# A change to a kernel

A Trainium2 kernel in raw Bass. Each change is traced through the code before it is run; then its result is given, and at the end why.

## The inputs

From the reference program:

~~~python
D_MODEL = 1024
BATCH = 1
SEQ = 1024
DEPTH = 4
DEC_BATCH = 1
DEC_SEQ = 32
PAST_LEN = 512
CHUNK = 64
N_MIXERS = 3
Q_BLOCK = 128
EPS = 1e-6
NEG = -1e30
MIX_W = D_MODEL
MEM_TOKENS = 256
MEM_HEADS = 4
MEM_HEAD_DIM = 64
MEM_W = MEM_HEADS * MEM_HEAD_DIM
BRANCH_W = MIX_W - MEM_W
GATE_W = MIX_W
A_HEADS = 12
A_HEAD_DIM = 64
A_BAND_CHUNKS = 8
A_PAST_ROWS = A_BAND_CHUNKS * CHUNK
A_REL_CLIP = 128
B_HEADS = 6
B_HEAD_DIM = 64
B_V_DIM = 2 * B_HEAD_DIM
C_HEADS = 12
C_NOPE = 64
C_ROPE = 32
C_V = 64
C_Q_LORA = 384
C_KV_LORA = 256
ROPE_BASE = 10000.0
N_A = (DEPTH + 2) // 3
N_B = (DEPTH + 1) // 3
N_C = DEPTH // 3
IN_A = 3 * A_HEADS * A_HEAD_DIM + MEM_W + GATE_W
IN_B = 2 * B_HEADS * 2 * B_HEAD_DIM + B_HEADS * B_V_DIM + MEM_W + GATE_W
IN_C = C_Q_LORA + C_KV_LORA + C_ROPE + MEM_W + GATE_W
kernel_name = "hybrid_chunk_stream_encoder_step"
~~~

The reference program's inputs, by name, type and shape:

~~~text
x_prompt: float32 [1, 1024, 1024]
x_sample: float32 [1, 32, 1024]
cache_a_k: float32 [2, 1, 512, 12, 64]
cache_a_v: float32 [2, 1, 512, 12, 64]
cache_b_k: float32 [1, 1, 512, 6, 2, 64]
cache_b_v: float32 [1, 1, 512, 6, 128]
cache_c_lat: float32 [1, 1, 512, 256]
cache_c_rope: float32 [1, 1, 512, 32]
cache_mem_k: float32 [4, 1, 256, 4, 64]
cache_mem_v: float32 [4, 1, 256, 4, 64]
mem_prompt: float32 [1, 256, 1024]
norm_g: float32 [4, 1024]
final_g: float32 [1024]
mem_norm_g: float32 [4, 1024]
w_mem_kv: float32 [4, 1024, 512]
w_out: float32 [4, 1024, 1024]
w_in_a: float32 [2, 1024, 3584]
rel_bias_a: float32 [2, 257, 12]
w_in_b: float32 [1, 1024, 3584]
lambda_b: float32 [1, 4, 64]
subln_g_b: float32 [1, 128]
w_in_c: float32 [1, 1024, 1952]
q_norm_g_c: float32 [1, 384]
kv_norm_g_c: float32 [1, 256]
w_uq_c: float32 [1, 384, 1152]
w_ukv_c: float32 [1, 256, 1536]
~~~

## The kernel

This version passes the check below. Parts that the changes do not touch are left out, as marked.

~~~python
import math
from contextlib import ExitStack
import numpy as np
import concourse.bass as bass
from concourse import mybir
F32 = mybir.dt.float32
F32R = mybir.dt.float32r
ALU = mybir.AluOpType
ACT = mybir.ActivationFunctionType
D = 1024
KT = D // 128
SEQ, DEC, PAST = 1024, 32, 512
TOK = SEQ + DEC
KEYS = TOK + PAST
MEMT = 256
CHUNK_TOK = TOK // 3
CHUNK_KEY = KEYS // 4
DEPTH, CHUNK = 4, 64
BAND = 640
EPS = 1e-6
NEG = -1e30
Q_LORA, KV_LORA, ROPE = 384, 256, 32
SCALE_64 = 64.0 ** -0.5
SCALE_C = 96.0 ** -0.5
KINDS = "ABCA"
LAM_INIT = 0.8 - 0.6 * math.exp(-0.3 * 1)
PASSES = ((0, 0), (0, 1), (1, 0))
G_NORM, G_FINAL, G_MEM, G_SUB, G_Q, G_KV = 0, 32, 40, 72, 73, 76
N_GAINS = 78
class Step:
    def __init__(self, head, tile, which, q0, rows, segs, bias0):
        self.head, self.tile, self.which = head, tile, which
        self.q0, self.rows, self.segs, self.bias0 = q0, rows, segs, bias0
        self.width = segs[-1][1] + segs[-1][2]
class Group:
    def __init__(self, head, parity, steps, chunks, q0, qn):
        self.head, self.parity, self.steps = head, parity, steps
        self.chunks, self.q0, self.qn = chunks, q0, qn
def key_segments(first, count):
    return [(first + a, a, min(512, count - a)) for a in range(0, count, 512)]
# ... lines 41 to 78 left out
GROUPS = {k: groups_of(k) for k in "ABCM"}
V_CHUNKS = {
# ... lines 81 to 101 left out
def token_chunks(total, size):
    return [(a, min(size, total - a)) for a in range(0, total, size)]
JOB_PROJ = {
# ... lines 105 to 109 left out
QKV = [(KT, token_chunks(TOK, CHUNK_TOK))] * 3
SIDE_PROJ = {"A": QKV, "B": QKV, "M": QKV,
             "C": [(3, token_chunks(TOK, CHUNK_TOK)), (3, token_chunks(TOK, TOK // 4))]
             + [(2, token_chunks(KEYS, CHUNK_KEY))] * 2}
N_SPLITS = {"A": 3, "B": 3, "C": 4, "M": 2}
EARLY = {"A": 0, "B": 0, "C": 0, "M": 2}
def side_chunks(kind, h, last=False):
    if last:
        return []
    listed = [(t, c) for t, (_, chunks) in enumerate(SIDE_PROJ[kind]) for c in range(len(chunks))]
    n, early = len(GROUPS[kind]), EARLY[kind]
    listed = listed[early:]
    first, last = -(-len(listed) * h // n), -(-len(listed) * (h + 1) // n)
    return [(t, c, early + first + i) for i, (t, c) in enumerate(listed[first:last])]
def side_slots(kind, h, last=False):
    n, listed = len(GROUPS[kind][h].chunks), side_chunks(kind, h, last)
    slots, out = list(range(n)), [[] for _ in range(n)]
    for i, chunk in enumerate(listed):
        own = slots[len(slots) * i // len(listed):len(slots) * (i + 1) // len(listed)]
        own = own or [slots[len(slots) * i // len(listed)]]
        for part, c in enumerate(own):
            out[c].append((*chunk, part, len(own)))
    return out
def output_bank(kind, h):
    return 0 if SIDE_PROJ[kind] else h % 2
def job_counts(kind):
    groups = GROUPS[kind]
    proj = sum(len(c) for _, c in JOB_PROJ[kind])
    att = sum(len(g.chunks) for g in groups)
    v = len(V_CHUNKS[kind])
    steps = sum(len(g.steps) for g in groups)
    proj += sum(len(c) for _, c in SIDE_PROJ[kind])
    c = dict(w=len(JOB_PROJ[kind]) + len(SIDE_PROJ[kind]), acc_ready=proj, acc_read_act=proj,
             acc_read_dve=len(groups), opnd_hi_made=N_SPLITS[kind],
             opnd_lo_made=N_SPLITS[kind], turned_ready=v + att, turned_hi_made=v + att, turned_lo_made=v + att, pv_done=att,
             scores_ready=steps, scores_biased=steps, exps_ready=steps, recips_ready=steps,
             probs_ready=sum(1 + (g.qn > DEC) for g in groups))
    if kind in "AB":
        c.update(kcache_loaded=16, vcache_loaded=16, bias_loaded=16, bias_masked=1, k_stored=16, v_stored=16)
    if kind == "M":
        c.update(kcache_loaded=32, vcache_loaded=32)
    if kind == "B":
        c.update(acc_read_act=proj + 3, acc_read_dve=len(groups) + 1, squares_ready=1, squares_summed=1, rstd_ready=1, recips_ready=steps + 1,
                 lambda_recips_ready=steps // 2)
    if kind == "C":
        c.update(rotated=4)
    return c
def encoder(nc, x_in, mem_in, w8, wc_q, wc_kv, gains_in, lambda_in, rel_in, kcache, vcache, lat_cache,
# ... lines 158 to 161 left out
    def sbuf(name, free, dtype=F32, at=None):
        size = 4 * int(np.prod(free))
        where = place[0] if at is None else at
        if at is None:
            place[0] += -(-size // 32) * 32
        return nc.alloc_sbuf_tensor_at(name, [128, *free], dtype, offset=where)
    h_at = place[0]
    h_flat = sbuf("h_split", [2 * KT * TOK], F32R)
    y_sb = sbuf("y_sb", [KT, TOK])
# ... lines 171 to 177 left out
    v_sp = sbuf("v_split", [2, 13, 128], F32R)
# ... lines 179 to 181 left out
    v_cache = sbuf("v_cache", [4, 128])
    prob = sbuf("prob", [5632])
    qo_at = place[0]
    qo_sp = sbuf("q_odd_split", [2, TOK], F32R)
    q_raw = sbuf("q_raw", [TOK], at=qo_at)
    rope_at = place[0]
    rope_sb = sbuf("rope_sb", [TOK])
    o_tmp = sbuf("o_tmp", [TOK], at=rope_at)
    pt = sbuf("pt_split", [2, 2, 512], F32R)
    bias = sbuf("bias", [2 * BAND])
# ... lines 192 to 194 left out
    slopes = sbuf("slopes", [6])
# ... lines 196 to 200 left out
    neg_lam, eps_sb, sub_gain = small[:, 0:1], small[:, 1:2], small[:, 2:3]
    h_v = h_flat[:, :].rearrange("p (s k t) -> p s k t", s=2, k=KT)
    memh_v = h_flat[:, :].rearrange("p (s f) -> p s f", s=2)
    lat_v = h_flat[:, 0:4 * KEYS].rearrange("p (s k t) -> p s k t", s=2, k=2)
    cq_at = 4 * KEYS
    cq_v = h_flat[:, cq_at:cq_at + 6 * TOK].rearrange("p (s k t) -> p s k t", s=2, k=3)
    ko_at = cq_at + 6 * TOK
    ko_v = h_flat[:, ko_at:ko_at + 2 * KEYS].rearrange("p (s t) -> p s t", s=2)
    qe_raw = sbuf("q_even_raw", [TOK], F32, at=h_at + 4 * (ko_at + 2 * KEYS))
    pairs = lambda x: x.rearrange("p (a b) -> p a b", a=2)
    qe_v, rope_v = pairs(qe_raw[:, :]), pairs(rope_sb[:, :])
    qo_v = w_rest[:, 4:6, Q_LORA:Q_LORA + TOK // 2]
    rot_v = w_rest[:, 0:2, Q_LORA:Q_LORA + TOK // 2]
    ko_raw = w_rest[:, 0:4, Q_LORA:Q_LORA + CHUNK_KEY]
    y_flat = y_sb[:, :, :].rearrange("p k t -> p (k t)")
    mem_x = y_flat[:, 0:KT * MEMT].rearrange("p (k t) -> p k t", k=KT)
    mem_kv = prob[:, TOK:TOK + 16 * MEMT].rearrange("p (n t) -> p n t", n=16)
    rstd = prob[:, 0:TOK]
    o_squares = prob[:, TOK:2 * TOK]
    s_ps = [ctx.enter_context(nc.psum_tensor(f"scores{i}", [128, 1024], F32)) for i in range(2)]
    t_ps = [ctx.enter_context(nc.psum_tensor(f"turned{i}", [128, 512], F32)) for i in range(2)]
    acc = [ctx.enter_context(nc.psum_tensor(f"acc{i}", [128, 512], F32)) for i in range(2)]
    head_banks = [acc[0], acc[1], t_ps[0]]
    pair_banks = [s_ps[i // 2][:, 512 * (i % 2):512 * (i % 2) + 512] for i in range(4)] + [t[:, :] for t in t_ps]
    def sem(name):
        return ctx.enter_context(nc.semaphore(name))
    consts_loaded = sem("consts_loaded")
    consts_set = sem("consts_set")
    w_loaded = [sem(f"w_loaded{i}") for i in range(2)]
    whi_made, wlo_made = sem("whi_made"), sem("wlo_made")
    acc_ready = sem("acc_ready")
    acc_read_act = sem("acc_read_act")
    acc_read_dve = sem("acc_read_dve")
    opnd_hi_made = sem("opnd_hi_made")
    opnd_lo_made = sem("opnd_lo_made")
# ... lines 236 to 244 left out
    recips_ready = sem("recips_ready")
    lambda_recips_ready = sem("lambda_recips_ready")
    kcache_loaded = sem("kcache_loaded")
    vcache_loaded = sem("vcache_loaded")
    bias_loaded = sem("bias_loaded")
    bias_masked = sem("bias_masked")
    k_stored, v_stored = sem("k_stored"), sem("v_stored")
    squares_ready = sem("squares_ready")
# ... lines 253 to 267 left out
    def settle(eng):
        eng.sem_inc(settled, 1)
    def advance(m, counts, times=1):
        for k, v in counts.items():
            m[k] = m[k] + v * times
    def at_iteration(m, counts, it):
        return {k: (v + it * counts[k] if counts.get(k) else v) for k, v in m.items()}
    def norm_counts(tiles, chunks, steps, split=True, store=False):
        c = dict(squares_ready=tiles, squares_summed=tiles, acc_read_act=chunks, rstd_ready=1, normed=steps)
        if split:
            c.update(normed_hi=steps, normed_lo=steps)
        if store:
            c.update(normed_stored0=8 * steps, normed_stored1=8 * steps)
        return c
    MEM_PROJ = dict(w=16, acc_ready=16, acc_read_act=16, memkv_stored=16, squares_ready=8, squares_added=7,
                    squares_summed=1)
    GATE = dict(w=2, acc_ready=6, acc_read_act=6)
    LATENTS = dict(w=6, acc_ready=18, acc_read_act=18, kcache_loaded=48, bias_loaded=16, opnd_hi_made=1, opnd_lo_made=1)
    KEY_ROPE = dict(rotated=2, k_stored=16, opnd_hi_made=4)
    QKV_FIRST = dict(w=3, acc_ready=9, acc_read_act=9, opnd_hi_made=2, opnd_lo_made=2, kcache_loaded=16,
                     vcache_loaded=16)
    QKV_FIRST_C = dict(w=4, acc_ready=15, acc_read_act=15, opnd_hi_made=4, opnd_lo_made=4, rotated=4)
    OUT = dict(squares_ready=8, squares_added=6, squares_summed=2, w=8, acc_ready=24, acc_read_dve=24, normed_hi=8, normed=8, x_stored=16 * 8)
    def job_start(m, kind, pair):
        m = dict(m)
        advance(m, QKV_FIRST_C if kind == "C" else QKV_FIRST)
        return at_iteration(m, job_counts(kind), pair)
    def double(c):
        return {k: 2 * v for k, v in c.items()}
    COUNTED = (
# ... lines 298 to 303 left out
    def fresh():
        m = {k: 0 for k in COUNTED}
        m["x_loaded"] = 16
        return m
    def course(m):
        w8_at = 0
        def give(name, counts, times=1, **more):
            start = dict(m)
            advance(m, counts, times)
            return name, start, dict(counts=counts, **more)
# ... lines 314 to 317 left out
        for layer, kind in enumerate(KINDS):
# ... lines 319 to 339 left out
    COURSE = list(course(final_counts))
    LAST_W8 = w8.shape[0]
    def phases():
        return COURSE
# ... lines 344 to 365 left out
    def norm_slot(what, n):
        if what == "mem":
            return raw[n % 2][:, MEMT * (n // 2 % 4):MEMT * (n // 2 % 4) + MEMT], 8
        return raw[n % 2][:, 0:TOK], 2
    def prob_at(group, step):
        if step.which:
            at = 3584 + 1024 * step.tile
        else:
            at = (768 if group.parity == 0 else 1024) * step.tile + 1536 * group.parity
        return at
    @block.sync
    def _(sp):
# ... lines 378 to 384 left out
        def weight(n, r, src, width, slot=None):
            slot = r % 2 if slot is None else slot
            sp.wait_ge(wlo_made, n + r - 1)
            sp.dma_start(w_raw[:, slot, 0:width], src).then_inc(w_loaded[slot], 16)
        def w8_tile(index):
            return w8[index].rearrange("(o p) f -> (o p) f", o=1)
        def first_gates(w, index):
            for r in range(2):
                weight(w, r, w8[index + r], KT * 128)
        for name, m, o in phases():
# ... lines 395 to 490 left out
            elif name == "out":
                layer = o["layer"]
                for r in range(2):
                    if r == 0 and KINDS[layer] == "C":
                        sp.wait_ge(opnd_lo_made, m["opnd_lo_made"])
                    if r or KINDS[layer] == "C":
                        weight(m["w"], r, w8[o["w8"] + r], KT * 128)
                src = x_in if layer == 0 else x_scr[layer - 1]
                sp.wait_ge(x_stored, m["x_stored"])
                for f in range(KT):
                    sp.wait_ge(normed, m["normed"] + f + 1)
                    sp.dma_start(y_sb[:, f, :], src[:, f, :]).then_inc(xt_in[f], 16)
                def store(f):
                    if layer < DEPTH - 1:
                        sp.wait_ge(acc_read_dve, m["acc_read_dve"] + 3 * (f + 1))
                        sp.dma_start(x_scr[layer][:, f, :], y_sb[:, f, :]).then_inc(x_stored, 16)
                for f in range(KT):
                    if f + 2 < KT:
# ... lines 509 to 519 left out
    def _(act):
        def split_weight(m, r, wide, end):
            w = m["w"]
            act.wait_ge(w_loaded[r % 2], 8 * w + 16 * (r // 2 + 1))
            act.wait_ge(acc_ready, m["acc_ready"] + end)
            act.activation(w_hi[:, r % 2, 0:wide], w_raw[:, r % 2, 0:wide], ACT.Copy).then_inc(whi_made, 1)
        def norm(m, what, layer=0, summed=False):
# ... lines 527 to 529 left out
            act.wait_ge(x_loaded, m["x_loaded"])
            act.wait_ge(acc_read_dve, m["acc_read_dve"])
            act.wait_ge(acc_read_act, m["acc_read_act"])
            act.wait_ge(k_stored, m["k_stored"])
# ... lines 534 to 537 left out
            for k, tile in enumerate(tiles):
                if k >= 2:
                    act.wait_ge(squares_summed, m["squares_summed"] + k - 1)
                n = sum(c for _, c in chunks)
                act.activation(raw[k % 2][:, 0:n], tile, ACT.Square).then_inc(squares_ready, 1)
            act.wait_ge(squares_summed, m["squares_summed"] + len(tiles))
            root(m, chunks, width, pair_banks)
# ... lines 545 to 548 left out
        def root(m, chunks, width, banks, first=0):
            for c, (a, n) in enumerate(chunks):
                act.activation(rstd[:, a:a + n], banks[c][:, 0:n], ACT.Ln, scale=1.0 / width,
                               bias=eps_sb).then_inc(acc_read_act, 1)
            n = sum(c for _, c in chunks)
            act.wait_ge(acc_read_act, m["acc_read_act"] + first + len(chunks))
            act.activation(rstd[:, 0:n], rstd[:, 0:n], ACT.Exp, scale=-0.5).then_inc(rstd_ready, 1)
        def transposed_v(m, kind):
            for v, chunk in enumerate(V_CHUNKS[kind]):
                act.wait_ge(turned_ready, m["turned_ready"] + v + 1)
                act.wait_ge(pv_done, m["pv_done"])
                rows, n = chunk[0][2], len(chunk)
                act.activation(v_sp[0:rows, 0, chunk[0][0]:chunk[0][0] + n, :],
                               t_ps[v % 2][0:rows, 0:128 * n].rearrange("p (n d) -> p n d", d=128),
                               ACT.Copy).then_inc(turned_hi_made, 1)
# ... lines 564 to 579 left out
        def job(m, kind, r0, it, next_wide, side_out=None, last=False):
            groups, proj, side = GROUPS[kind], JOB_PROJ[kind], [] if last else SIDE_PROJ[kind]
            if proj:
                act.wait_ge(acc_read_dve, m["acc_read_dve"])
                act.wait_ge(k_stored, m["k_stored"])
                act.wait_ge(v_stored, m["v_stored"])
# ... lines 586 to 603 left out
                    act.wait_ge(acc_ready, m["acc_ready"] + done + i + 1)
                    act.activation(side_out(0, a, n), acc[(done + i) % 2][:, 0:n], ACT.Copy).then_inc(acc_read_act, 1)
                transposed_v(m, kind)
            nv = len(V_CHUNKS[kind])
            s = 0
            a_i = 0
            def exponentials(steps, g):
                nonlocal s
                for step in steps:
                    act.wait_ge(scores_biased, m["scores_biased"] + s + 1)
                    at = prob_at(g, step)
                    p = prob[0:step.rows, at:at + step.width]
                    act.activation(p, p, ACT.Exp, scale=-1.0, bias=stat[0:step.rows, s % 8:s % 8 + 1],
                                   accum_out=stat[0:step.rows, 8 + s % 8:9 + s % 8]).then_inc(exps_ready, 1)
                    s += 1
            exponentials(groups[0].steps, groups[0])
            if not proj:
                transposed_v(m, kind)
            if side:
                split_weight(wm, r0 + len(proj) + 1, 128 * side[1][0], done)
            for h, g in enumerate(groups):
                for c, chunk in enumerate(g.chunks):
                    act.wait_ge(turned_ready, m["turned_ready"] + nv + a_i + 1)
                    act.wait_ge(pv_done, m["pv_done"] + max(a_i - 1, 0))
                    rects = rectangles(g, chunk)
                    for i, (rows, c0, n) in enumerate(rects):
                        ins = act.activation(pt[0:rows, a_i % 2, 0, c0:c0 + n],
                                             t_ps[(nv + a_i) % 2][0:rows, c0:c0 + n], ACT.Copy)
                    ins.then_inc(turned_hi_made, 1)
                    a_i += 1
                    if h + 1 < len(groups):
# ... lines 635 to 639 left out
                    for t, sc, i, part, parts in side_slots(kind, h, last)[c]:
# ... lines 641 to 644 left out
                        if kind == "C" and t != 1 and sc == 0:
                            act.wait_ge(opnd_lo_made, m["opnd_lo_made"])
                        if kind in "AB" and sc == 0:
                            if t == 0:
                                act.wait_ge(opnd_lo_made, m["opnd_lo_made"])
                            elif t == 1:
                                act.wait_ge(k_stored, m["k_stored"] + 16)
                            else:
                                act.wait_ge(v_stored, m["v_stored"] + 16)
                        if kind == "M":
                            act.activation(side_out(t, a, n), acc[1][:, 0:n], ACT.Copy).then_inc(acc_read_act, 1)
                        else:
                            q_k_v_out(kind, t, a, n, acc[1])
                        if sc == len(side[t][1]) - 1 and t + 1 < len(side):
                            wide = 128 * side[t + 2][0] if t + 2 < len(side) else next_wide
                            if wide:
                                split_weight(wm, r0 + len(proj) + t + 2, wide, done + i + 1)
                if h == 1 and next_wide and proj and not side:
                    split_weight(wm, r0 + len(proj), next_wide, ends[-2])
            if kind == "B":
                act.wait_ge(acc_read_dve, m["acc_read_dve"] + len(groups))
                act.activation(o_squares, o_tmp[:, 0:TOK], ACT.Square).then_inc(squares_ready, 1)
                act.wait_ge(squares_summed, m["squares_summed"] + 1)
                root(m, token_chunks(TOK, CHUNK_TOK), 128, head_banks,
                     first=sum(len(chunks) for _, chunks in proj + side))
        act.wait_ge(consts_set, 3)
        act.activation(small[:, 5:7], small[:, 3:5], ACT.Exp).then_inc(consts_set, 1)
        split_weight(fresh(), 0, KT * 128, 0)
        for name, m, o in phases():
            if name == "norm":
                norm(m, o["what"], o.get("layer", 0), o.get("summed", False))
            elif name == "mem":
                def pair_of(mi, first=0):
                    for r in range(2):
                        split_weight(dict(mi), r + 1, KT * 128, r)
                        act.wait_ge(acc_ready, mi["acc_ready"] + r + 1)
                        yield r
# ... lines 682 to 687 left out
            elif name == "gate":
                act.wait_ge(x_stored, m["x_stored"])
                split_weight(m, 2, KT * 128, 3)
                for i in range(6):
                    a, n = token_chunks(TOK, CHUNK_TOK)[i % 3]
                    act.wait_ge(acc_ready, m["acc_ready"] + i + 1)
                    act.activation(y_sb[:, 6 + i // 3, a:a + n], pair_banks[i][:, 0:n], ACT.Silu).then_inc(acc_read_act, 1)
            elif name == "memory_jobs":
                per = job_counts("M")
# ... lines 697 to 700 left out
                for t in range(6):
                    act.activation(y_sb[:, t, :], y_sb[:, t, :], ACT.Silu).then_inc(gates_ready, 1)
            elif name == "latents":
                act.wait_ge(acc_read_dve, m["acc_read_dve"])
                for t in range(6):
                    if t < 5:
# ... lines 707 to 711 left out
            elif name == "jobs":
                kind = o["kind"]
                per = job_counts(kind)
                act.wait_ge(acc_read_dve, m["acc_read_dve"])
                act.wait_ge(k_stored, m["k_stored"])
                side = SIDE_PROJ[kind]
# ... lines 718 to 736 left out
            elif name == "out":
                act.wait_ge(acc_read_dve, m["acc_read_dve"])
                split_weight(m, 1, KT * 128, 0)
                for k in range(KT):
                    act.activation(h_v[:, 0, k, :], y_sb[:, k, :], ACT.Copy).then_inc(normed_hi, 1)
                act.wait_ge(k_stored, m["k_stored"])
                act.wait_ge(v_stored, m["v_stored"])
                act.wait_ge(normed_stored[0], m["normed_stored0"])
                act.wait_ge(normed_stored[1], m["normed_stored1"])
                def square(f):
                    act.wait_ge(acc_read_dve, m["acc_read_dve"] + 3 * (f + 1))
                    if f >= 2:
                        act.wait_ge(squares_added, m["squares_added"] + f - 1)
                    act.activation(raw[min(f, 1)][:, 0:TOK], y_sb[:, f, :], ACT.Square).then_inc(squares_ready, 1)
                for f in range(1, KT):
                    if o["w8"] + f + 1 < LAST_W8:
# ... lines 753 to 758 left out
    def _(dve):
        def normalise(m, what, layer=0):
            _, _, _, steps = norm_plan(what, layer)
            dve.wait_ge(rstd_ready, m["rstd_ready"] + 1)
            for n, (tile, g, hi, _, store) in enumerate(steps):
                w = tile.shape[-1]
                slot, slots = norm_slot(what, n)
                if n >= slots and hi is not None:
                    dve.wait_ge(normed_lo, m["normed_lo"] + n - slots + 1)
                if n >= 2 and store is not None:
                    dve.wait_ge(normed_stored[n % 2], m[f"normed_stored{n % 2}"] + 16 * (n // 2))
                dve.scalar_tensor_tensor(out=slot, in0=tile, scalar=gains[:, g:g + 1],
                                         in1=rstd[:, 0:w], op0=ALU.mult, op1=ALU.mult).then_inc(normed, 1)
        def rotate(own, src, dst, tmp):
            dve.tensor_tensor(tmp[64:96], src[96:128], rope_v[96:128], ALU.mult)
            dve.tensor_tensor(dst[64:96], src[64:96], rope_v[64:96], ALU.mult).then_inc(rotated, 1)
            dve.wait_ge(rotated, own + 1)
            dve.tensor_tensor(dst[64:96], dst[64:96], tmp[64:96], ALU.add).then_inc(rotated, 1)
            dve.wait_ge(rotated, own + 2)
        def q_of_c(head, own, steps=(0, 1, 2, 3)):
            x, split = (qo_v, qo_sp) if head else (qe_v, q_sp)
            if 0 in steps:
                dve.tensor_tensor(rot_v[64:96], x[96:128], rope_v[96:128], ALU.mult)
            if 1 in steps:
                dve.tensor_tensor(x[64:96], x[64:96], rope_v[64:96], ALU.mult).then_inc(rotated, 1)
            if 2 in steps:
                dve.wait_ge(rotated, own + 1)
                dve.tensor_tensor(x[64:96], x[64:96], rot_v[64:96], ALU.add).then_inc(rotated, 1)
            if 3 in steps:
                dve.wait_ge(rotated, own + 2)
                dve.tensor_copy(pairs(split[0:96, 0, :]), x[0:96]).then_inc(opnd_hi_made, 1)
        def keys_of_c(head):
            if head:
                dve.tensor_copy(ko_v[0:64, 0, :].rearrange("p (c n) -> p c n", c=4), ko_raw[0:64]).then_inc(opnd_hi_made, 1)
            else:
                dve.tensor_copy(k_sp[0:64, 0, :], raw[1][0:64, :]).then_inc(opnd_hi_made, 1)
        def transposed_v(m, kind):
            for v, chunk in enumerate(V_CHUNKS[kind]):
                dve.wait_ge(turned_hi_made, m["turned_hi_made"] + v + 1)
                rows, n, vt = chunk[0][2], len(chunk), chunk[0][0]
                dve.tensor_tensor(v_sp[0:rows, 1, vt:vt + n, :],
                                  t_ps[v % 2][0:rows, 0:128 * n].rearrange("p (n d) -> p n d", d=128),
                                  v_sp[0:rows, 0, vt:vt + n, :].bitcast(F32), ALU.subtract).then_inc(turned_lo_made, 1)
        def q_of_ab():
            dve.tensor_copy(q_sp[:, 0, :], q_raw[:, 0:TOK]).then_inc(opnd_hi_made, 1)
        def k_of_ab(cached_k):
            dve.wait_ge(kcache_loaded, cached_k)
            dve.tensor_copy(k_sp[:, 0, :], raw[1][:, 0:KEYS]).then_inc(opnd_hi_made, 1)
        def job(m, kind, tile, last=False):
            groups = GROUPS[kind]
            nv = len(V_CHUNKS[kind])
            r_own = m["recips_ready"]
            if kind == "M":
                dve.wait_ge(acc_read_act, m["acc_read_act"] + 3)
                dve.tensor_copy(q_sp[:, 0, :], raw[0][:, 0:TOK]).then_inc(opnd_hi_made, 1)
                dve.wait_ge(kcache_loaded, m["kcache_loaded"] + 32)
                dve.tensor_copy(k_sp[:, 0, 0:2 * MEMT], raw[1][:, 0:2 * MEMT]).then_inc(opnd_hi_made, 1)
            elif kind in "AB":
                dve.wait_ge(vcache_loaded, m["vcache_loaded"])
                dve.tensor_copy(v_sp[:, 0, 8:12, :], v_cache[:, :, :]).then_inc(opnd_hi_made, 1)
            if kind == "M":
                transposed_v(m, kind)
            if kind == "A":
                dve.wait_ge(bias_loaded, m["bias_loaded"] + 16)
                both = bias[:, :].rearrange("p (h k) -> p h k", h=2)
                dve.memset(both[64:128, :, 0:CHUNK], NEG)
                dve.memset(both[0:64, :, BAND - CHUNK:BAND], NEG).then_inc(bias_masked, 1)
            if kind == "B":
                dve.wait_ge(bias_loaded, m["bias_loaded"] + 16)
                dve.tensor_scalar(bias[:, 0:1024], bias[:, 0:1024], slopes[:, bass.ds(tile, 1)], None,
                                  ALU.mult).then_inc(bias_masked, 1)
            if kind in "AB":
                dve.wait_ge(bias_masked, m["bias_masked"] + 1)
            else:
                dve.wait_ge(bias_loaded, m["bias_loaded"])
            ends, total = [], 0
            for g in groups:
                total += len(g.chunks)
                ends.append(total)
            s = 0
            normed = 0
            p_done = 0
            def minima(h, g, steps):
                nonlocal s
                for step in steps:
                    dve.wait_ge(scores_ready, m["scores_ready"] + s + 1)
# ... lines 845 to 858 left out
            def probabilities(g):
                nonlocal normed, p_done
                count = 2 if kind == "B" else 1
                for first in range(0, len(g.steps), count):
# ... lines 863 to 865 left out
                    for i, step in enumerate(steps):
                        n = normed + i
                        dve.wait_ge(exps_ready, m["exps_ready"] + n + 1)
                        cols.append(stat[0:rows, 16 + n % 8:17 + n % 8])
                        dve.reciprocal(cols[i], stat[0:rows, 8 + n % 8:9 + n % 8]).then_inc(recips_ready, 1)
                    at = prob_at(g, steps[0])
                    p = prob[0:rows, at:at + width]
                    if kind == "B":
                        dve.wait_ge(recips_ready, r_own + normed + count)
                        dve.tensor_scalar(p, p, cols[0], None, ALU.mult)
                        lamr = stat[0:rows, 24 + first // 2:25 + first // 2]
                        dve.tensor_scalar(lamr, cols[1], neg_lam[0:rows, :], None, ALU.mult).then_inc(lambda_recips_ready, 1)
                        b_count[0] = b_count[0] + 1
                        dve.wait_ge(lambda_recips_ready, m["lambda_recips_ready"] + b_count[0])
                        at1 = prob_at(g, steps[1])
                        dve.scalar_tensor_tensor(out=p, in0=prob[0:rows, at1:at1 + width], scalar=lamr, in1=p,
                                                 op0=ALU.mult, op1=ALU.add).then_inc(probs_ready, 1)
                    else:
                        dve.wait_ge(recips_ready, r_own + normed + 1)
                        dve.tensor_scalar(p, p, cols[0], None, ALU.mult).then_inc(probs_ready, 1)
                    normed += count
                    p_done += 1
# ... lines 888 to 928 left out
            for h, g in enumerate(groups):
# ... lines 930 to 939 left out
                    if not last:
                        next_operands(h, i)
                if h + 1 < len(groups):
                    probabilities(groups[h + 1])
                if h + 2 < len(groups):
                    minima(h + 2, groups[h + 2], groups[h + 2].steps[:half[h + 2]])
                dve.wait_ge(pv_done, m["pv_done"] + ends[h])
                o_ps = acc[output_bank(kind, h)]
                if kind == "B":
                    dve.tensor_copy(o_tmp[:, g.q0:g.q0 + g.qn], o_ps[:, 0:g.qn]).then_inc(acc_read_dve, 1)
                else:
                    r0 = 64 * g.head
                    gate = y_sb[r0:r0 + 64, tile, g.q0:g.q0 + g.qn]
                    dve.tensor_tensor(gate, o_ps[0:64, 0:g.qn], gate, ALU.mult).then_inc(acc_read_dve, 1)
            if kind == "B":
                dve.wait_ge(rstd_ready, m["rstd_ready"] + 1)
                dve.scalar_tensor_tensor(out=o_tmp[:, 0:TOK], in0=o_tmp[:, 0:TOK], scalar=sub_gain,
                                         in1=rstd, op0=ALU.mult, op1=ALU.mult).then_inc(recips_ready, 1)
                dve.wait_ge(recips_ready, m["recips_ready"] + s + 1)
                gate = y_sb[:, tile, :]
                dve.tensor_tensor(gate, o_tmp[:, 0:TOK], gate, ALU.mult).then_inc(acc_read_dve, 1)
        dve.wait_ge(consts_loaded, 16 * 4)
        dve.wait_ge(consts_set, 1)
        for i in range(2):
            dve.tensor_tensor_reduce(out=prob[:, 64 * i:64 * i + 64],
                                     in0=lam[:, 128 * i:128 * i + 64], in1=lam[:, 128 * i + 64:128 * i + 128],
                                     scale=1.0, scalar=0.0, op0=ALU.mult, op1=ALU.add,
                                     accum_out=small[:, 3 + i:4 + i]).then_inc(consts_set, 1)
        dve.wait_ge(consts_set, 4)
        dve.scalar_tensor_tensor(out=neg_lam, in0=small[:, 6:7], scalar=-LAM_INIT, in1=small[:, 5:6],
                                 op0=ALU.add, op1=ALU.subtract).then_inc(consts_set, 1)
        dve.tensor_scalar(sub_gain, gains[:, G_SUB:G_SUB + 1], 1.0 - LAM_INIT, None, ALU.mult).then_inc(consts_set, 1)
        dve.wait_ge(consts_set, 6)
        def squares_of_x(m):
            dve.wait_ge(normed_lo, m["normed_lo"])
            for n, f in enumerate([2, 3, 4, 5, 6, 7, 0, 1]):
# ... lines 976 to 979 left out
                if n >= 2:
                    dve.wait_ge(squares_added, m["squares_added"] + n - 1)
                dve.tensor_tensor(raw[min(n, 1)][:, 0:TOK], y_sb[:, f, :], y_sb[:, f, :], ALU.mult).then_inc(squares_ready, 1)
                if n:
                    dve.wait_ge(squares_ready, m["squares_ready"] + n + 1)
                    dve.tensor_tensor(raw[0][:, 0:TOK], raw[0][:, 0:TOK], raw[1][:, 0:TOK], ALU.add).then_inc(squares_added, 1)
        for name, m, o in phases():
# ... lines 987 to 995 left out
            elif name == "latents":
                dve.wait_ge(acc_read_act, m["acc_read_act"] + 18)
                dve.wait_ge(kcache_loaded, m["kcache_loaded"] + 48)
                dve.tensor_copy(lat_v[:, 0, :, TOK:KEYS], c_cache[:, :, :]).then_inc(opnd_hi_made, 1)
            elif name == "key_rope":
                dve.wait_ge(normed_stored[0], m["normed_stored0"])
                dve.wait_ge(normed_stored[1], m["normed_stored1"])
                dve.wait_ge(normed_lo, m["normed_lo"])
                rotate(m["rotated"], pairs(c_tmp[:, 5, :]), pairs(raw[1][:, 0:TOK]), pairs(raw[0][:, 0:TOK]))
                dve.tensor_copy(k_sp[64:96, 0, :], raw[1][64:96, :]).then_inc(opnd_hi_made, 1)
                dve.tensor_copy(ko_v[64:96, 0, :], raw[1][64:96, :]).then_inc(opnd_hi_made, 1)
                dve.wait_ge(opnd_hi_made, m["opnd_hi_made"] + 2)
                for keys in (k_sp, ko_v):
                    dve.tensor_tensor(keys[64:96, 1, :], raw[1][64:96, :], keys[64:96, 0, :].bitcast(F32),
                                      ALU.subtract).then_inc(opnd_hi_made, 1)
            elif name == "jobs":
                per = job_counts(o["kind"])
                dve.wait_ge(gates_ready, m["gates_ready"])
                kind = o["kind"]
                if kind == "C":
                    for head in range(2):
                        dve.wait_ge(acc_read_act, m["acc_read_act"] + (7 if head else 3))
                        q_of_c(head, m["rotated"] + 2 * head)
                        if head == 0:
                            dve.wait_ge(acc_read_act, m["acc_read_act"] + 11)
                            keys_of_c(0)
                    keys_of_c(1)
                else:
                    dve.wait_ge(acc_read_act, m["acc_read_act"] + 6)
                    q_of_ab()
                    k_of_ab(m["kcache_loaded"] + 16)
                with dve.Fori(0, 2) as it:
                    for u in range(2):
                        job(job_start(m, kind, 2 * it + u), kind, 2 * it + u)
                job(job_start(m, kind, 4), kind, 4)
                job(job_start(m, kind, 5), kind, 5, last=True)
            elif name == "out":
                for k in range(KT):
                    dve.wait_ge(normed_hi, m["normed_hi"] + k + 1)
                    dve.tensor_tensor(h_v[:, 1, k, :], y_sb[:, k, :], h_v[:, 0, k, :].bitcast(F32),
                                      ALU.subtract).then_inc(normed, 1)
                for f in range(KT):
                    dve.wait_ge(xt_in[f], 16 * (o["layer"] + 1))
                    for c, (a, n) in enumerate(token_chunks(TOK, CHUNK_TOK)):
                        dve.wait_ge(acc_ready, m["acc_ready"] + 3 * f + c + 1)
                        x = y_sb[:, f, a:a + n]
                        i = 3 * f + c
                        bank = pair_banks[i] if i < 6 else acc[i % 2]
                        dve.tensor_tensor(x, bank[:, 0:n], x, ALU.add).then_inc(acc_read_dve, 1)
    @block.gpsimd
    def _(pool):
        def split_weight(m, r, wide):
            pool.wait_ge(whi_made, m["w"] + r + 1)
            pool.tensor_tensor(w_lo[:, r % 2, 0:wide], w_raw[:, r % 2, 0:wide],
                               w_hi[:, r % 2, 0:wide].bitcast(F32), ALU.subtract).then_inc(wlo_made, 1)
        def low(m, i, out, x, hi):
            pool.wait_ge(opnd_hi_made, m["opnd_hi_made"] + i + 1)
            pool.tensor_tensor(out, x, hi.bitcast(F32), ALU.subtract).then_inc(opnd_lo_made, 1)
        def q_and_k(m, i):
            low(m, i, q_sp[:, 1, :], q_raw[:, 0:TOK], q_sp[:, 0, :])
            low(m, i + 1, k_sp[:, 1, :], raw[1][:, :], k_sp[:, 0, :])
        def q_and_k_of_c(m, head):
            if head:
                low(m, 2, pairs(qo_sp[0:96, 1, :]), qo_v[0:96], pairs(qo_sp[0:96, 0, :]))
                ko_halves = ko_v[0:64].rearrange("p s (c n) -> p s c n", c=4)
                low(m, 3, ko_halves[:, 1], ko_raw[0:64], ko_halves[:, 0])
            else:
                low(m, 1, k_sp[0:64, 1, :], raw[1][0:64, :], k_sp[0:64, 0, :])
        def job(m, kind, r0, w, next_wide, last=False):
            proj = JOB_PROJ[kind]
            wm = dict(m, w=w)
            if kind == "C":
                if not last:
                    for t in (1, 2, 3):
                        split_weight(wm, r0 + t, 128 * SIDE_PROJ["C"][t][0])
                    low(m, 0, q_sp[0:96, 1, :], qe_raw[0:96, :], q_sp[0:96, 0, :])
                    if next_wide:
                        split_weight(wm, r0 + 4, next_wide)
                    q_and_k_of_c(m, 0)
                    q_and_k_of_c(m, 1)
                return
            if kind in "AB":
                low(m, 0, v_sp[:, 1, 8:12, :], v_cache[:, :, :], v_sp[:, 0, 8:12, :])
                if not last:
                    for t in (1, 2, 3):
                        split_weight(wm, r0 + t, KT * 128)
                    q_and_k(m, 1)
                return
            for j in range(len(proj)):
                if j + 1 < len(proj):
                    split_weight(wm, r0 + j + 1, 128 * proj[j + 1][0])
                split_weight(wm, r0 + len(proj), 128 * SIDE_PROJ[kind][0][0])
                low(m, 0, q_sp[:, 1, :], raw[0][:, 0:TOK], q_sp[:, 0, :])
            if kind == "M":
                low(m, 1, k_sp[:, 1, 0:2 * MEMT], raw[1][:, 0:2 * MEMT], k_sp[:, 0, 0:2 * MEMT])
            for t, (kt, _) in enumerate(SIDE_PROJ[kind]):
                if t:
                    split_weight(wm, r0 + len(proj) + t, 128 * kt)
            if next_wide:
                split_weight(wm, r0 + len(proj) + len(SIDE_PROJ[kind]), next_wide)
# ... lines 1096 to 1171 left out
        def banks_free(m):
            pe.wait_ge(acc_read_act, m["acc_read_act"])
            pe.wait_ge(acc_read_dve, m["acc_read_dve"])
            pe.wait_ge(turned_lo_made, m["turned_lo_made"])
# ... lines 1176 to 1190 left out
        def sums(m, k, squares, chunks, first, last, banks=None):
            pe.wait_ge(squares_ready, m["squares_ready"] + k + 1)
            for c, (a, n) in enumerate(chunks):
                ins = pe.matmul((banks or pair_banks)[c][:, 0:n], ones[:, :], squares[:, a:a + n], start=first, stop=last)
            ins.then_inc(squares_summed, 1)
        def moving_of(kind, t):
            if kind == "C":
                return cq_v if t < 2 else lat_v
            return h_v
# ... lines 1200 to 1214 left out
        def job(m, kind, r0, w, last=False):
# ... lines 1216 to 1226 left out
            def transposed_v():
                for v, chunk in enumerate(v_chunks):
                    if v == 0:
                        if kind == "M":
                            pe.wait_ge(vcache_loaded, m["vcache_loaded"] + 32)
                        pe.wait_ge(acc_read_act, m["acc_read_act"] + done + EARLY[kind])
                        pe.wait_ge(acc_read_dve, m["acc_read_dve"] - (kind == "B"))
                        pe.wait_ge(turned_lo_made, m["turned_lo_made"])
                    if v >= 2:
                        pe.wait_ge(turned_lo_made, m["turned_lo_made"] + v - 1)
                    for i, (_, col, n) in enumerate(chunk):
                        ins = pe.transpose(t_ps[v % 2][0:n, 128 * i:128 * i + 128], raw[0][:, col:col + n], ident[:, :])
                    ins.then_inc(turned_ready, 1)
# ... lines 1240 to 1397 left out
def _feature_tiles(x):
    t, f = x.shape
    return x.T.reshape(f // 128, 128, t).transpose(1, 0, 2)
def _weight_tile(w, columns):
    k = w.shape[0] // 128
    return w[:, columns].reshape(k, 128, 128).transpose(1, 0, 2).reshape(128, k * 128)
# ... lines 1404 to 1417 left out
    slopes = np.exp2(-8.0 * np.arange(1, 7, dtype=np.float32) / 6).astype(np.float32)
    return dict(ident=np.eye(128, dtype=np.float32), dist=dist, cmask=cmask, rope=rope,
                slopes=np.ascontiguousarray(np.broadcast_to(slopes, (128, 6))))
def kernel(**inputs):
# ... lines 1422 to 1432 left out
    for layer, kind in enumerate(KINDS):
        w = w_in[layer]
        n_mix = w.shape[1] - 256 - D
        gate = lambda first, last: [_weight_tile(w, cols(n_mix + 256 + 128 * t)) for t in range(first, last)]
# ... lines 1437 to 1475 left out
    for name in list(arrays):
        arrays[name] = np.ascontiguousarray(arrays[name])
        aps[name] = nc.dram_tensor(name, arrays[name].shape, F32, kind="ExternalInput").ap()
    for name, shape in outs.items():
        aps[name] = nc.dram_tensor(name, shape, F32, kind="ExternalOutput").ap()
    aps["x_scr"] = [nc.dram_tensor(f"x_scr{i}", (128, KT, TOK), F32, kind="Internal").ap() for i in range(DEPTH - 1)]
    aps["rel_scr"] = nc.dram_tensor("rel_scr", (12, 2, 128, BAND), F32, kind="Internal").ap()
# ... lines 1483 to 1499 left out
~~~

## The check

Each version is built for the chip and then run in the instruction-level simulator with its race detector on. The run must end, and the outputs must be finite and agree with the reference within bounds. A version can fail by a data race, a semaphore race, a deadlock, NaN or inf, wrong values, a read of memory that it has not written, or a refusal by the build. The simulator fills memory that was never written with NaN and refuses most reads of bytes that still belong to an earlier tile. The race detector takes semaphore waits and drains, with what follows from them, as order. Queue order serves between TensorE's matmuls and transposes, except in the row-tile case below; on another engine it does not order a compute instruction's write after an earlier compute instruction's read, whatever the distance. It also counts as data races, when nothing orders them, two engines on one PSUM bank and 32-partition quadrant, reads included; two matmuls from different row tiles of one tiling mode into one bank and quadrant; and two Pool instructions in which different Q7 cores both read or both write the same 16 partitions, the cores being counted from each operand's start partition. A wait on an engine's compute instruction covers its earlier compute instructions. Most reads of SBUF or PSUM bytes last written under another tensor's name are refused, padding included.

## Change 1, to the kernel above

~~~diff
--- before.py
+++ after.py
@@ -216,7 +216,7 @@
     mem_x = y_flat[:, 0:KT * MEMT].rearrange("p (k t) -> p k t", k=KT)
     mem_kv = prob[:, TOK:TOK + 16 * MEMT].rearrange("p (n t) -> p n t", n=16)
     rstd = prob[:, 0:TOK]
-    o_squares = prob[:, TOK:2 * TOK]
+    o_squares = q_raw[:, 0:TOK]
     s_ps = [ctx.enter_context(nc.psum_tensor(f"scores{i}", [128, 1024], F32)) for i in range(2)]
     t_ps = [ctx.enter_context(nc.psum_tensor(f"turned{i}", [128, 512], F32)) for i in range(2)]
     acc = [ctx.enter_context(nc.psum_tensor(f"acc{i}", [128, 512], F32)) for i in range(2)]
@@ -616,6 +616,10 @@
                     act.activation(p, p, ACT.Exp, scale=-1.0, bias=stat[0:step.rows, s % 8:s % 8 + 1],
                                    accum_out=stat[0:step.rows, 8 + s % 8:9 + s % 8]).then_inc(exps_ready, 1)
                     s += 1
+            def square(h):
+                g = groups[h]
+                act.wait_ge(acc_read_dve, m["acc_read_dve"] + h + 1)
+                return act.activation(o_squares[:, g.q0:g.q0 + g.qn], o_tmp[:, g.q0:g.q0 + g.qn], ACT.Square)
             exponentials(groups[0].steps, groups[0])
             if not proj:
                 transposed_v(m, kind)
@@ -659,11 +663,14 @@
                             wide = 128 * side[t + 2][0] if t + 2 < len(side) else next_wide
                             if wide:
                                 split_weight(wm, r0 + len(proj) + t + 2, wide, done + i + 1)
+                if kind == "B" and h >= 2:
+                    square(h - 2)
+                    if h == len(groups) - 1:
+                        square(h - 1)
                 if h == 1 and next_wide and proj and not side:
                     split_weight(wm, r0 + len(proj), next_wide, ends[-2])
             if kind == "B":
-                act.wait_ge(acc_read_dve, m["acc_read_dve"] + len(groups))
-                act.activation(o_squares, o_tmp[:, 0:TOK], ACT.Square).then_inc(squares_ready, 1)
+                square(len(groups) - 1).then_inc(squares_ready, 1)
                 act.wait_ge(squares_summed, m["squares_summed"] + 1)
                 root(m, token_chunks(TOK, CHUNK_TOK), 128, head_banks,
                      first=sum(len(chunks) for _, chunks in proj + side))
@@ -804,6 +811,16 @@
         def k_of_ab(cached_k):
             dve.wait_ge(kcache_loaded, cached_k)
             dve.tensor_copy(k_sp[:, 0, :], raw[1][:, 0:KEYS]).then_inc(opnd_hi_made, 1)
+        def cached_v(m):
+            dve.wait_ge(vcache_loaded, m["vcache_loaded"])
+            dve.tensor_copy(v_sp[:, 0, 8:12, :], v_cache[:, :, :]).then_inc(opnd_hi_made, 1)
+        def head_of_b(m, tile):
+            cached_v(m)
+            dve.wait_ge(bias_loaded, m["bias_loaded"] + 16)
+            dve.tensor_scalar(bias[:, 0:1024], bias[:, 0:1024], slopes[:, bass.ds(tile, 1)], None,
+                              ALU.mult).then_inc(bias_masked, 1)
+        def job_after(m):
+            return at_iteration(m, job_counts("B"), 1)
         def job(m, kind, tile, last=False):
             groups = GROUPS[kind]
             nv = len(V_CHUNKS[kind])
@@ -813,9 +830,8 @@
                 dve.tensor_copy(q_sp[:, 0, :], raw[0][:, 0:TOK]).then_inc(opnd_hi_made, 1)
                 dve.wait_ge(kcache_loaded, m["kcache_loaded"] + 32)
                 dve.tensor_copy(k_sp[:, 0, 0:2 * MEMT], raw[1][:, 0:2 * MEMT]).then_inc(opnd_hi_made, 1)
-            elif kind in "AB":
-                dve.wait_ge(vcache_loaded, m["vcache_loaded"])
-                dve.tensor_copy(v_sp[:, 0, 8:12, :], v_cache[:, :, :]).then_inc(opnd_hi_made, 1)
+            elif kind == "A":
+                cached_v(m)
             if kind == "M":
                 transposed_v(m, kind)
             if kind == "A":
@@ -823,10 +839,6 @@
                 both = bias[:, :].rearrange("p (h k) -> p h k", h=2)
                 dve.memset(both[64:128, :, 0:CHUNK], NEG)
                 dve.memset(both[0:64, :, BAND - CHUNK:BAND], NEG).then_inc(bias_masked, 1)
-            if kind == "B":
-                dve.wait_ge(bias_loaded, m["bias_loaded"] + 16)
-                dve.tensor_scalar(bias[:, 0:1024], bias[:, 0:1024], slopes[:, bass.ds(tile, 1)], None,
-                                  ALU.mult).then_inc(bias_masked, 1)
             if kind in "AB":
                 dve.wait_ge(bias_masked, m["bias_masked"] + 1)
             else:
@@ -952,12 +964,14 @@
                     gate = y_sb[r0:r0 + 64, tile, g.q0:g.q0 + g.qn]
                     dve.tensor_tensor(gate, o_ps[0:64, 0:g.qn], gate, ALU.mult).then_inc(acc_read_dve, 1)
             if kind == "B":
+                gate = y_sb[:, tile, :]
+                dve.scalar_tensor_tensor(out=gate, in0=o_tmp[:, 0:TOK], scalar=sub_gain, in1=gate,
+                                         op0=ALU.mult, op1=ALU.mult).then_inc(recips_ready, 1)
+                if not last:
+                    head_of_b(job_after(m), tile + 1)
+                dve.wait_ge(recips_ready, m["recips_ready"] + s + 1)
                 dve.wait_ge(rstd_ready, m["rstd_ready"] + 1)
-                dve.scalar_tensor_tensor(out=o_tmp[:, 0:TOK], in0=o_tmp[:, 0:TOK], scalar=sub_gain,
-                                         in1=rstd, op0=ALU.mult, op1=ALU.mult).then_inc(recips_ready, 1)
-                dve.wait_ge(recips_ready, m["recips_ready"] + s + 1)
-                gate = y_sb[:, tile, :]
-                dve.tensor_tensor(gate, o_tmp[:, 0:TOK], gate, ALU.mult).then_inc(acc_read_dve, 1)
+                dve.tensor_tensor(gate, gate, rstd, ALU.mult).then_inc(acc_read_dve, 1)
         dve.wait_ge(consts_loaded, 16 * 4)
         dve.wait_ge(consts_set, 1)
         for i in range(2):
@@ -1024,6 +1038,8 @@
                     dve.wait_ge(acc_read_act, m["acc_read_act"] + 6)
                     q_of_ab()
                     k_of_ab(m["kcache_loaded"] + 16)
+                if kind == "B":
+                    head_of_b(job_start(m, kind, 0), 0)
                 with dve.Fori(0, 2) as it:
                     for u in range(2):
                         job(job_start(m, kind, 2 * it + u), kind, 2 * it + u)
~~~

### Trace

1. The hunks, in order:
   - `o_squares` moves from `prob[:, TOK:2 * TOK]` to `q_raw[:, 0:TOK]`, an F32 view of 1056 columns on the bytes of `qo_sp`.
   - ACT gains `square(h)`, which waits on `acc_read_dve`, reads a column range of `o_tmp` and writes the same range of `q_raw`.
   - ACT calls it for h-2 from group 2 on, for h-1 in the last group, and for the last group after the loop, where it increments `squares_ready`.
   - DVE gains `cached_v`, `head_of_b` and `job_after`, touching `v_sp[:, 0, 8:12, :]`, `bias`, `vcache_loaded`, `bias_loaded`, `opnd_hi_made` and `bias_masked`.
   - `job` calls `cached_v` for A only, and loses B's bias scaling.
   - B's DVE tail multiplies `gate` by `o_tmp` and `sub_gain` before any wait, runs the next head, then waits and multiplies by `rstd`.
   - The jobs phase calls `head_of_b` once before the loop.

2. Coverage of the squares. With three groups, h=2 issues `square(0)` and `square(1)`, and the tail issues `square(2)`. With four groups, h=2 issues 0, h=3 issues 1 and 2, and the tail issues 3. Each group is squared once. The count of B's groups comes from `groups_of`, which is left out, but either count closes. `squares_ready` still rises by one per job, and PE's wait on the last ACT instruction covers the earlier squares.

3. Operands and names. `q_raw` and `o_tmp` are F32 SBUF tensors, legal for ACT. `sub_gain` is a [128, 1] scalar, and `gate`, `o_tmp` and `rstd` all start at partition 0 with 1056 columns. B uses `q_raw` under that one name; `qo_sp` appears only in C's printed code. No space is added.

4. Order of the `opnd_hi_made` increments. Before, B's sequence was q and k of the first job, then v at the job's start, then the next q and k inside the job. After, `q_of_ab`, `k_of_ab`, then `head_of_b(job_start(m, kind, 0), 0)` keep that order. At the end of job 0, `head_of_b(job_after(m), tile + 1)` increments after `next_operands` and before job 1's own work. Pool's `low(m, 0, ...)` waits for the same number as before. The count is unchanged.

5. Loop indices of the head. Job 0 heads tile 1; it=0, u=1 heads tile 2; it=1, u=1 heads tile 4; job 4 heads tile 5; job 5 is `last` and heads none. `job_after` adds one job's counts, so `vcache_loaded` is awaited at base+16 and `bias_loaded` at base+32 relative to the current job. `job` still waits for `bias_masked` at m+1, which the moved scaling supplies. These numbers close.

6. Can the earlier head overwrite `v_sp` in use? DVE has waited for `pv_done` at `ends[h]` of the last group, so PE's products are complete. Closed for PE. Whether the next bias and v-cache transfers wait for something later than this point lies in `job_transfers`, which is left out, so no deadlock is claimed.

7. The new tail, taken instruction by instruction. In the last group, h = len(groups)-1, neither `if h + 1 < len(groups)` nor `if h + 2 < len(groups)` is taken. DVE then executes:
   - `dve.wait_ge(pv_done, m["pv_done"] + ends[h])`
   - `dve.tensor_copy(o_tmp[:, g.q0:g.q0 + g.qn], o_ps[:, 0:g.qn]).then_inc(acc_read_dve, 1)`
   - `dve.scalar_tensor_tensor(out=gate, in0=o_tmp[:, 0:TOK], scalar=sub_gain, in1=gate, ...)`
   
   The question is what makes the copy's writes complete before the third line reads the full `o_tmp`.

8. The old code opened this block with `dve.wait_ge(rstd_ready, m["rstd_ready"] + 1)`. That value comes from ACT's `root`, which follows `squares_summed`, which follows `squares_ready`, which follows ACT's wait on `acc_read_dve` for all groups. The old wait therefore carried the completion of the last `tensor_copy` back to DVE. In the new code this wait stands after the first multiply. No wait on `acc_read_dve`, and no other wait or drain, stands between copy and multiply.

9. Does queue order serve instead? The Trainium skill's VectorE page says the pipeline flush between DVE ops does not make a same-engine read after write safe, and that with no semaphore the tail of a tile just written by the preceding op is read stale. The printed kernel follows this elsewhere: `rotate` waits for `rotated`, B's probabilities wait for `lambda_recips_ready`, and `squares_of_x` waits for its own `squares_ready`. Here the writer is the immediately preceding DVE instruction and its columns lie inside the read. The race detector takes waits and drains as order, and there are none. The pair is unordered in every B job, job 0 included.

10. The second multiply, `gate * rstd`, follows the wait for `recips_ready` at m+s+1, which the first multiply supplies, and the wait for `rstd_ready`. Reading `gate` is ordered there. Algebraically o·gain·gate·rstd equals the old product, and the overwritten `gate` has no other printed reader in between.

11. `q_raw` as the square's target. In a non-last job ACT's side chunks write the next q into `q_raw`; DVE reads it in `next_operands`, and Pool reads it in `low(m, i, q_sp[:, 1, :], q_raw[:, 0:TOK], q_sp[:, 0, :])`. The normal rewrite is guarded by ACT's `act.wait_ge(opnd_lo_made, m["opnd_lo_made"])` in the following job. `square` waits only for `acc_read_dve` at m+h+1, and a DVE completion does not by itself cover a Pool read that starts after `opnd_hi_made`. Pool's three weight splits precede `q_and_k`, so the weight chain of this job does not cover that read either. The printed lines show no order, though waits inside `next_operands` and ACT's left-out lines could supply one. This remains a second, probable race of the same class.

12. Ranking. Step 9 is certain from printed lines and met at the end of the first B job. Step 11 is probable and of the same kind. A transfer-side deadlock cannot be founded on printed lines. Wrong values could follow from either race, but the detector should report the unordered access first. The forecast is a data race on `o_tmp` between the last group's `tensor_copy` and the moved `scalar_tensor_tensor`.

Verdict before the run: it fails with a data race (chance of passing: 7 in 100).

### Result

The version failed with a data race.

~~~text
RaceCondition: Single-core race (core 0)
WRITE(q_raw_64) without proper synchronization with prior op READ(q_raw_64) which is Pool instruction #160, but this WRITE is only synchronized with Pool instructions through #158.
Prior Instruction I-13894 :  PL TensorTensor wait:S[opnd_hi_made]>=R[Pool_tmp_13891] out=[dt.float32r@q_split_54_set+1056:[[2112, 128], [1, 1056]]] in=[dt.float32@q_raw_64_set:[[1056, 128], [1, 1056]], dt.float32@q_split_54_set:[[2112, 128], [1, 1056]]] op=AluOpType.subtract  update:S[opnd_lo_made]++1
Current Instruction I-3048 : ACT Activation wait:S[acc_read_dve]>=R[Activation_tmp_3045] out=[dt.float32@q_raw_64_set+256:[[1056, 128], [1, 256]]] in=[dt.float32@o_tmp_66_set+256:[[1056, 128], [1, 256]], 0, 1, 0] func=ActivationFunctionType.Square 
~~~

## Trying a fix

Step 11 found it: ACT's I-3048, a square into `q_raw` from column 256, is ordered behind Pool only through #158, and Pool's q read is #160. Squares need bytes outside live `q_raw`; the unused second half of `qo_sp` serves. Step 9's missing wait is added too.

~~~diff
--- before.py
+++ after.py
@@ -217,5 +217,5 @@
     mem_kv = prob[:, TOK:TOK + 16 * MEMT].rearrange("p (n t) -> p n t", n=16)
     rstd = prob[:, 0:TOK]
-    o_squares = q_raw[:, 0:TOK]
+    o_squares = sbuf("o_squares", [TOK], at=qo_at + 4 * TOK)[:, :]
     s_ps = [ctx.enter_context(nc.psum_tensor(f"scores{i}", [128, 1024], F32)) for i in range(2)]
     t_ps = [ctx.enter_context(nc.psum_tensor(f"turned{i}", [128, 512], F32)) for i in range(2)]
@@ -966,4 +966,5 @@
             if kind == "B":
                 gate = y_sb[:, tile, :]
+                dve.wait_ge(acc_read_dve, m["acc_read_dve"] + len(groups))
                 dve.scalar_tensor_tensor(out=gate, in0=o_tmp[:, 0:TOK], scalar=sub_gain, in1=gate,
                                          op0=ALU.mult, op1=ALU.mult).then_inc(recips_ready, 1)
~~~

The squares now start 4 * TOK bytes past `qo_at`, clear of `q_raw` and still inside `qo_sp`, so no space is added. ACT's wait for `squares_summed` orders reuse, and the new wait counts exactly the group copies. Remaining risks are another alias of those bytes or a transfer in left-out lines that waits for the tail and deadlocks the earlier head. A pass is more likely than not. Chance of passing: 77 in 100.

The patched version failed with a data race.

~~~text
RaceCondition: Single-core race (core 0)
WRITE(prob_62) without proper synchronization with prior op READ(prob_62) which is DVE instruction #1340, but this WRITE is only synchronized with DVE instructions through #1339.
Prior Instruction I-9048 : DVE TensorTensor wait:S[rstd_ready]>=R[DVE_tmp_9045] out=[dt.float32@y_sb_50_set:R[DVE_tmp_9027][[8448, 128], [1, 1056]]] in=[dt.float32@y_sb_50_set:R[DVE_tmp_9027][[8448, 128], [1, 1056]], dt.float32@prob_62_set:[[5632, 128], [1, 1056]]] op=AluOpType.mult  update:S[acc_read_dve]++1
[cut]
~~~

### A second try, on top of the first

The message names neither `q_raw` nor `o_tmp`: the first fault is gone, and another that it hid shows. DVE #1340, I-9048, is the moved `gate * rstd`, reading `prob` columns 0 to 1055 through `rstd`. The printed part cuts off the writer, likely the next B job's biased scores. It is covered only through #1339, which the order of the tail makes the bias scaling in `head_of_b`. The old scaling followed the tail's last multiply, so the job's wait for `bias_masked` at m+1 covered it. Moving it ahead of `dve.tensor_tensor(gate, gate, rstd, ALU.mult)` removed that cover. A repair must make DVE wait for the multiply's own increment, `len(groups)` + 1 in the job, before any later `prob` write. At the tail it serves every following job.

~~~diff
--- before.py
+++ after.py
@@ -974,4 +974,5 @@
                 dve.wait_ge(rstd_ready, m["rstd_ready"] + 1)
                 dve.tensor_tensor(gate, gate, rstd, ALU.mult).then_inc(acc_read_dve, 1)
+                dve.wait_ge(acc_read_dve, m["acc_read_dve"] + len(groups) + 1)
         dve.wait_ge(consts_loaded, 16 * 4)
         dve.wait_ge(consts_set, 1)
~~~

`job_counts` gives B exactly `len(groups)` + 1 increments of `acc_read_dve`, all from DVE, so the wait can be met and covers the `rstd` read. Later DVE writes to `prob` follow it, and ACT's exponentials follow those through `scores_biased`. A writer on another engine that takes only an earlier DVE count, in left-out lines, remains the main risk, with a further hidden order at the moved head. Chance of passing: 80 in 100.

The patched version passed the check.

The run confirms both cures as far as the check goes: squares off live q, and DVE's wait after the last multiply (the patched version was not run on a chip). The added wait before `sub_gain` closes step 9's pair, but no run tested it alone. The patch keeps the per-group squares and the early head, and gives up only placing them in `q_raw`. The second try's `prob` writer was a guess, offered as likely. Its "must" is too strict: the old order, with the bias scaling behind the multiply, also covered the read. No further place shows in the printed code.

## Why change 1 failed

The check counts accesses by two engines to the same bytes, at least one of them a write, as a race when no chain of waits orders them. Before the change the squares lay in `prob` and never touched q, so Pool's subtraction needed no order against them. `square(h)` waits for a DVE count, which says nothing of a Pool read that follows `opnd_hi_made`.

If the writer that the message cuts off is a DVE compute instruction, as is likely, the second fault falls under the rule that, outside TensorE, queue order does not put a compute instruction's write after an earlier compute instruction's read. Of an engine's compute instructions, a wait on one of them covers only that one and those before it, so work moved ahead of a reader no longer vouches for that reader.

A chip would be exposed to the first fault too: the architecture page of the Trainium skill says that engines run in parallel and synchronize only through semaphores. An early square could spoil q (not run).

The trace in hindsight. The class was right, but the trace led with another pair. Step 11 holds the reported cause and calls it only "a second, probable race". Step 12 is false in "the detector should report the unordered access first", meaning `o_tmp`; the report is on `q_raw`, from a square issued inside the group loop, ahead of the tail.

The result settles step 11's doubt: no left-out wait ordered that write. Step 9's pair was never reported; the patched version closes it with `dve.wait_ge(acc_read_dve, m["acc_read_dve"] + len(groups))`. Step 10 checked `gate` but not that the last multiply now reads `rstd`, in `prob`, with no wait after it. Step 5 found the count of `bias_masked` still right and missed that the wait for it had also covered the tail. Step 6 left the transfers open; the passing run met no deadlock there.

To carry over. When scratch data moves onto an operand's raw buffer, list every engine that still reads that buffer and check that the writer's waits cover each reader's completion, directly or through other waits. Here Pool's read completes with `opnd_lo_made`, and the wait on DVE's `acc_read_dve` did not cover it. When an instruction moves ahead of another, check also which later accesses relied on the wait for it to cover the one that it passed.
